# A change to a kernel

A Trainium2 kernel in raw Bass. Each change is traced through the code before it is run; then its result is given, and at the end why.

## The inputs

From the reference program:

~~~python
D_MODEL = 1024
BATCH = 1
SEQ = 256
DEPTH = 2
DEC_BATCH = 8
DEC_SEQ = 8
PAST_LEN = 2048
PAGE_SIZE = 128
POOL_GROUPS = 4
POOL_GROUP_DIM = 128
POOL_WIDTH = POOL_GROUPS * POOL_GROUP_DIM
POOL_WINDOWS = (2, 4, 8, 16)
POOL_BUF = max(POOL_WINDOWS) - 1
POOL_OUT_GROUP = D_MODEL // POOL_GROUPS
CONV_WIDTH = 512
CONV_KERNEL = 31
CONV_BUF = CONV_KERNEL - 1
DN_HEADS = 4
DN_DK = 128
DN_DV = 128
DN_QK = DN_HEADS * DN_DK
DN_V = DN_HEADS * DN_DV
QKV_WIDTH = 2 * DN_QK + DN_V
SHORT_KERNEL = 4
SHORT_BUF = SHORT_KERNEL - 1
CHUNK = 64
N_BRANCH = 3
POOL_OFF = 0
CONV_A_OFF = POOL_OFF + POOL_WIDTH
CONV_B_OFF = CONV_A_OFF + CONV_WIDTH
QKV_OFF = CONV_B_OFF + CONV_WIDTH
Z_OFF = QKV_OFF + QKV_WIDTH
DNA_OFF = Z_OFF + DN_V
DNB_OFF = DNA_OFF + DN_HEADS
GATE_OFF = DNB_OFF + DN_HEADS
IN_COLS = GATE_OFF + N_BRANCH * D_MODEL
D_FF = 2816
N_EXPERTS = 8
TOP_K = 2
D_FF_EXPERT = 1408
N_DENSE = (DEPTH + 1) // 2
N_MOE = DEPTH // 2
DEEPNORM_ALPHA = (2 * DEPTH) ** 0.25
~~~

The reference program's inputs, by name, type and shape:

~~~text
x_prompt: float32 [1, 256, 1024]
x_sample: float32 [8, 8, 1024]
state_pool: float32 [2, 8, 15, 512]
state_conv: float32 [2, 8, 30, 512]
state_qkv_conv: float32 [2, 8, 3, 1536]
state_delta: float32 [2, 8, 4, 128, 128]
w_in: float32 [2, 1024, 6664]
w_pool: float32 [2, 4, 128, 256]
pool_scale: float32 [2, 1024]
w_dw: float32 [2, 31, 512]
b_dw: float32 [2, 512]
conv_ln_g: float32 [2, 512]
conv_ln_b: float32 [2, 512]
w_conv_out: float32 [2, 512, 1024]
w_short: float32 [2, 4, 1536]
a_log: float32 [2, 4]
dt_bias: float32 [2, 4]
dn_norm_g: float32 [2, 128]
w_dn_out: float32 [2, 512, 1024]
w_out: float32 [2, 1024, 1024]
ln1_g: float32 [2, 1024]
ln1_b: float32 [2, 1024]
ffn_wg: float32 [1, 1024, 2816]
ffn_wu: float32 [1, 1024, 2816]
ffn_wd: float32 [1, 2816, 1024]
w_router: float32 [1, 1024, 8]
b_router: float32 [1, 8]
moe_wg: float32 [1, 8, 1024, 1408]
moe_wu: float32 [1, 8, 1024, 1408]
moe_wd: float32 [1, 8, 1408, 1024]
ln2_g: float32 [2, 1024]
ln2_b: float32 [2, 1024]
~~~

## The kernel

This version passes the check below. Parts that the changes do not touch are left out, as marked.

~~~python
import numpy as np
DEPTH, D, SEQ, NSEQ, TS = 2, 1024, 256, 8, 8
T = SEQ + NSEQ * TS
KT = D // 128
H = 4
CK, SK_, PB = 31, 4, 15
CB, SB = CK - 1, SK_ - 1
FT = 11
NE = 8
CAP = 128
ALPHA = (2 * DEPTH) ** 0.25
CHUNK = 64
# ... lines 13 to 50 left out
def build(nc, io):
# ... lines 52 to 57 left out
    with ctx:
# ... lines 59 to 86 left out
        (G, EXT) = lay(TOP, ("G", [128, 24, T], f32))
# ... lines 88 to 90 left out
        (qxp, qxs, qh, qT, kT, vT, Z, S, oT, tp, ts, TEMP) = lay(
            max(E1, E2), ("qxp", [128, 2, SB + SEQ], f32), ("qxs", [128, 2, NSEQ, SB + TS], f32),
            ("qh", [128, 12, NSEQ, SB], f32),
            ("qT", [128, H, T], f32), ("kT", [128, H, T], f32), ("vT", [128, H, T], f32), ("Z", [128, H, T], f32),
            ("S", [128, H, 128], f32), ("oT", [128, H, T], f32),
            ("tp", [128, 12, SB], f32), ("ts", [128, 12, NSEQ, SB], f32))
        (NT, YY, vb, kb, eg, aT, decT, dif, cacc, XX, T1, NN, kd, yb, E3) = lay(
            TEMP, *[(n, [128, H, 128], f32) for n in ("NT", "YY", "vb", "kb", "eg", "aT", "decT")],
# ... lines 99 to 101 left out
        gb, dec, uu, wT, vn, tt = XX, YY, XX, T1, NN, yb
# ... lines 103 to 166 left out
        dmm, d_act, d_dve = sem("dmm"), sem("d_act"), sem("d_dve")
        gb_made, dif_made, kdec_made, eg_made = sem("gb_made"), sem("dif_made"), sem("kdec_made"), sem("eg_made")
        arg_made, dec_made, x0_made, y0_made = sem("arg_made"), sem("dec_made"), sem("x0_made"), sem("y0_made")
        s_zero, rms_sq, rms_sum, rms_inv, o_made = sem("s_zero"), sem("rms_sq"), sem("rms_sum"), sem("rms_inv"), sem("o_made")
        vblk_made = sem("vblk_made")
        fraw_in = [sem(f"fraw_in{i}") for i in range(5)]
        f_hi, f_lo, f_done = sem("f_hi"), sem("f_lo"), sem("f_done")
        f_silu, f_uev, f_dev, f_h = sem("f_silu"), sem("f_uev"), sem("f_dev"), sem("f_h")
        f_hhi, f_hlo, acc_init = sem("f_hhi"), sem("f_hlo"), sem("acc_init")
        rt_done, rt_top, rt_exp, gx_made, gb_done, gb_copied = (
            sem("rt_done"), sem("rt_top"), sem("rt_exp"), sem("gx_made"), sem("gb_done"), sem("gb_copied"))
        xsum, asum, fsum, acc_summed = sem("xsum"), sem("asum"), sem("fsum"), sem("acc_summed")
        ab_made, ab_moved, rt_made, rt_moved = sem("ab_made"), sem("ab_moved"), sem("rt_made"), sem("rt_moved")
        pos_done, flag_made, gate_made = sem("pos_done"), sem("flag_made"), sem("gate_made")
        xt_mm, xt_act, xt_dve = sem("xt_mm"), sem("xt_act"), sem("xt_dve")
        m_raw = [sem(f"m_raw{i}") for i in range(MRAW)]
        m_hi, m_lo, m_done, m_up = sem("m_hi"), sem("m_lo"), sem("m_done"), sem("m_up")
        m_p, m_pt, m_ptc, m_gs, m_gsc, m_row = sem("m_p"), sem("m_pt"), sem("m_ptc"), sem("m_gs"), sem("m_gsc"), sem("m_row")
        tok_zero, tok_sum, tok_out = sem("tok_zero"), sem("tok_sum"), sem("tok_out")
        xg_in = [sem(f"xg_in{j}") for j in range(2)]
        m_g, m_xea, m_xev = sem("m_g"), sem("m_xea"), sem("m_xev")
        m_silu, m_h, m_t, m_thi, m_tlo = sem("m_silu"), sem("m_h"), sem("m_t"), sem("m_thi"), sem("m_tlo")
        m_yhi, m_ylo, m_sc, m_acc = sem("m_yhi"), sem("m_ylo"), sem("m_sc"), sem("m_acc")
        acc_ready = sem("acc_ready")
        block = ctx.enter_context(nc.Block())
        def rows(t):
            return 128 if t < 2 else 64
        def cols(t):
            return slice(128 * t, 128 * t + rows(t))
        def groups_of(u):
            return ["act"] if u < U_YP else ["act"] * 8 if u < U_YC else ["dve"] * 2 if u < U_WO else ["dve"]
        GROUPS = [k for u in range(NU) for k in groups_of(u)]
        FIRST = [sum(len(groups_of(v)) for v in range(u)) for u in range(NU)]
        def evicted(l, g):
            k = GROUPS[g]
            return (evict_act if k == "act" else evict_dve), l * GROUPS.count(k) + GROUPS[:g + 1].count(k)
        def bank_free(eng, l, g):
            n = l * len(GROUPS) + g - 4
            if n >= 0:
                eng.wait_ge(*evicted(*divmod(n, len(GROUPS))))
        def gbank(l, g):
# ... lines 208 to 228 stand in the diff
        PROD = [(t, n, e) for t in range(3) for n, e in products(t)]
        KINDS = [e for _, _, e in PROD]
        def number(l, t, name):
            return l * len(PROD) + [(a, b) for a, b, _ in PROD].index((t, name))
        def consumed(j):
            l, i = divmod(j, len(PROD))
            return (d_act if KINDS[i] == "act" else d_dve), l * KINDS.count(KINDS[i]) + KINDS[:i + 1].count(KINDS[i])
        def read(l, t, name):
            return consumed(number(l, t, name))
        def dbank(j):
            return PS[4 + j % 4]
        SPL, NSPL = {"d": 0, "c": 4, "o": 8, "m": 12, "x1": 20, "x2": 28}, 36
        def split(l, name, i):
            return 8 + l * NSPL + SPL[name] + i + 1
        def x_split(l):
            return 8 if l == 0 else split(l - 1, "x2", 7)
        LNT = [4, 8, 8]
        def ln_at(l, w):
            return l * sum(LNT) + sum(LNT[:w])
        def shifts(l, w):
            return 16 * l + 8 * (w - 1)
        def router_next(l, w):
            return (l, w) == (DEPTH - 1, 1)
        def sqs_at(l, w):
            return ln_at(l, w) - l - (w > 0)
        def conved(l, i):
            return tap_added, tap_at(l, i, CK - 1)
        def tap_at(l, i, k):
            return (4 * l + i) * CK + k + 1
        def e_range(l):
            return (0, 2) if l == 0 else (2, 2 + NE)
        def mwidth(i):
            return FUNIT if i < MG + MU else D
        def m_rest(n):
            return m_lo, n + 1
        def m_loaded(n):
            return m_raw[n % MRAW], (n // MRAW + 1) * 16
        XA0, XV0 = 6, 2
        def overflow(eng):
            eng.wait_ge(flag_made, 1)
            return eng.value_load(flag[0:1, 0:1], min_val=0, max_val=1) > 0
        STEPS = []
        def whole(u):
            return [("part", (u, p)) for p in range(4)] + [("unit", u)]
        for u in range(N_QKV):
            quarters = whole(u)
            STEPS += quarters[:2] + ([("ssq", u - 3)] if 3 <= u < 11 else []) + quarters[2:3]
            STEPS += ([("ab", 1)] if u == 5 else []) + quarters[3:]
            STEPS += ([("qact", u - 1)] if u else []) + [("qconv", u)]
            STEPS += [("ab", 0)] if u == 3 else []
            STEPS += [("root", 0)] if u == 10 else []
        fill = []
        for u in range(U_AB, U_YD - 2):
            if u == U_YP:
                fill += [("dsplit", 0), ("gap", 0), ("gap", 0)]
            if u == U_YC:
                fill += [("csplit", 0), ("gap", 0)]
            fill += whole(u)
            if U_AB <= u < U_POOL and (u - U_AB) % 2:
                fill += [("glu", (u - U_AB) // 2)]
        STEPS += [("qact", 11)] + fill[:8]
        fill = fill[8:]
        def pool_ops(i, part):
            return WINDOWS[i].bit_length() + (2 if part == 0 else 0)
        pools = [("pool", (i, part, s)) for i in range(4) for part in (1, 0) for s in range(pool_ops(i, part))]
        ptaps = [("ptap", (i, k)) for i in range(4) for k in range(CK)]
        LATE = 1.14
        WEIGHT = {"t": 1.93, "x": 0.08, "y": 1.51, "u": 0.88, "w": 0.72, "p": 0.42,
                  "k": 1.18, "v": 1.42, "A": 0.07, "n": 0.38, "s": 1.08}
        def weight(t, n):
            return WEIGHT.get(n[0], 1.0) * (LATE if t == 2 else 1.0)
        def ready(s):
# ... lines 301 to 306 stand in the diff
        queues = [(fill, len(fill), 0.0, total), (pools, len(pools), 14.0, early), (ptaps, len(ptaps), 5, early)]
        for t, n in CHAIN:
            STEPS += [("delta", (t, n))]
# ... lines 310 to 316 stand in the diff
        assert STEPS.index(("pool", (3, 0, 5))) < STEPS.index(("dsplit", 0))
        STEPS += [("delta", (2, "rs"))] + whole(U_YD - 2)
        for i in range(H):
            STEPS += [("delta", (2, f"b{i}")), ("rms", i)] + ([("osplit", i - 1)] if i else [])
        STEPS += [("osplit", H - 1)] + whole(U_YD - 1)
        for i in range(4):
            STEPS += whole(U_YD + i) + ([("mix", 2 * i - 2), ("mix", 2 * i - 1)] if i else [])
        STEPS += [("mix", 6), ("mix", 7)]
        for i in range(8):
            STEPS += ([("vblk", i // 2)] if i % 2 == 0 else []) + whole(U_WO + i) + [("delta", (2, f"s{i // 2}{i % 2}"))]
        STEPS += [("ln", 1)]
        @block.sync
        def _(sp):
            def load_block(l, b):
                n = l * NB + b
                if n >= 3:
                    m, c = divmod(n - 3, NB)
                    sp.wait_ge(w_lo, m * NU + min(2 * c + 2, NU))
                w = min(2, NU - 2 * b)
                sp.dma_start(raw[:, n % 3, 0:w, :], io["w_mix"][l, :, 2 * b:2 * b + w, :]).then_inc(raw_in[n % 3], 16)
            def load_experts(l):
                lo, hi = e_range(l)
                with sp.Fori(lo, hi) as e:
                    for i in range(FU):
                        sp.wait_ge(f_lo, e * FU + (i + 1))
                        k = KT if i < 2 * FT else FT
                        if l == 0:
                            o = i * UNIT if i < 2 * FT else 2 * FT * UNIT + (i - 2 * FT) * FUNIT
                            src = io["w_ffn"][bass.ds(e, 1), :, o:o + k * 128].rearrange("e p n -> p (e n)")
                            dst = fraw[:, i % 5, 0:k * 128]
                        else:
                            w = io["w_moe"][bass.ds(e - lo, 1)].rearrange("e p n -> p (e n)")
                            if i < 2 * FT:
                                o, n, c = (i % 2) * MG * FUNIT, FUNIT, i // 2
                            else:
                                o, n, c = (MG + MU) * FUNIT, D, i - 2 * FT
                            src = w[:, o:o + k * n].rearrange("p (k n) -> p k n", n=n)[:, :, 128 * c:128 * c + 128]
                            dst = fraw[:, i % 5, 0:k * 128].rearrange("p (k n) -> p k n", n=128)
                        sp.dma_start(dst, src).then_inc(fraw_in[i % 5], 16)
            sp.dma_start(X[:, 0:4, :], io["x"][:, 0:4, :]).then_inc(xa_in, 16)
            for l in range(DEPTH):
# ... lines 358 to 386 left out
                sp.wait_ge(*read(l, 1, "s1"))
                sp.dma_start(io["o_delta_p"][l], S[:, :, :]).then_inc(out_done, 16)
                for h in range(H):
                    sp.wait_ge(*read(l, 2, f"s{h}1"))
# ... lines 391 to 411 left out
        def _(pool):
# ... lines 413 to 427 left out
            def tap(l, i, k):
# ... lines 429 to 433 left out
                pool.tensor_tensor(cacc[:, i, :], cacc[:, i, :], G[:, 20 + n % 4, :], ALU.add).then_inc(tap_added, 1)
# ... lines 435 to 485 left out
        def _(act):
# ... lines 487 to 500 left out
            def unit(l, u):
# ... lines 502 to 521 left out
                elif u < U_POOL:
                    i = (u - U_AB) // 2
                    if (u - U_AB) % 2 == 0:
                        act.activation(cxp[:, i, CB:], pr, ACT.Copy, scale=0.5)
                        act.activation(cxs[:, i, :, CB:], sa, ACT.Copy, scale=0.5).then_inc(evict_act, 1)
                    else:
                        if i:
                            act.wait_ge(glu_done, l * 4 + i)
                        act.activation(std[:, :], bank[:, 0:T], ACT.Tanh, scale=0.5).then_inc(evict_act, 1)
# ... lines 531 to 533 left out
                elif u < U_G:
# ... lines 535 to 538 left out
                    act.activation(sq[:, i % 2, :], bank[:, 0:T], ACT.Tanh, scale=0.5).then_inc(evict_act, 1)
                else:
                    act.activation(G[:, u - U_G, :], bank[:, 0:T], ACT.Tanh, scale=0.5).then_inc(evict_act, 1)
            def part(l, u, p):
# ... lines 543 to 548 left out
                for m in (2 * p, 2 * p + 1):
# ... lines 550 to 553 left out
                    act.activation(yb[:, m % 2, :], gbank(l, g)[:, 0:T], ACT.Copy, scale=P(l, "pscale", m))\
                        .then_inc(evict_act, 1)
            def tap(l, i, k):
# ... lines 557 to 562 left out
                dst = cacc[:, i, :] if k == 0 else G[:, 20 + n % 4, :]
                kw = {"bias": P(l, "b_dw", i)} if k == 0 else {}
                f = ACT.Identity if k == 0 else ACT.Copy
                act.activation(dst[:, 0:SEQ], cxp[:, i, k:k + SEQ], f, scale=w, **kw)
                ins = act.activation(dst[:, SEQ:T].rearrange("p (b t) -> p b t", b=NSEQ), cxs[:, i, :, k:k + TS], f,
                                     scale=w, **kw)
# ... lines 569 to 574 left out
            def qact(l, i):
# ... lines 576 to 579 left out
                act.activation(yb[:, i % 2, :], dst, ACT.Tanh, scale=0.5).then_inc(qt_done, 1)
# ... lines 581 to 588 left out
            def ab_part(l, stage):
# ... lines 590 to 599 left out
                link(act.activation(tmp3[:, 1, :, :], tmp3[:, 1, :, :], ACT.Exp, scale=-1.0))
                act.activation(tmp3[:, 1, :, :], tmp3[:, 1, :, :], ACT.Ln, bias=1.0).then_inc(ab_act, 1)
                act.activation(tmp3[:, 2, 0, :], par[:, l, PAR["a_log"][0]:PAR["a_log"][0] + 4], ACT.Exp).then_inc(ab_act, 1)
                act.activation(sc[:, 1, :, :], ab[:, :, 4:8], ACT.Tanh, scale=0.5).then_inc(ab_act, 1)
            def ln(l, w):
# ... lines 605 to 614 left out
                act.activation(std[:, :], PS[7][:, 0:T], ACT.Sqrt, scale=1.0 / (128 * k),
# ... lines 616 to 618 left out
                        act.wait_ge(ln_norm, n0 + m + 1)
                        act.activation(X[:, m, :], X[:, m, :], ACT.Identity, bias=P(l, "ln2_b", m)).then_inc(aff_done, 1)
                    return
                if w == 1 and l == 0:
                    fhead(0, 0)
                    fhead(0, 1)
                elif w == 1:
                    mhead(0)
                    mhead(1)
                    return
                for m in range(k):
                    act.wait_ge(ln_norm, n0 + m + 1)
                    act.activation(Xh[:, m, :], X[:, m, :], ACT.Identity, bias=P(l, ("ln1_b", "ln2_b")[w - 1], m))\
                        .then_inc(split_hi, 1)
            def cnorm(l, stage):
                if stage == 1:
                    for m in range(4):
                        act.wait_ge(ln_norm, ln_at(l, 0) + m + 1)
                        act.activation(cacc[:, m, :], cacc[:, m, :], ACT.Identity, scale=P(l, "cg", m), bias=P(l, "cb", m))\
                            .then_inc(caff_done, 1)
                if stage == 2:
                    for m in range(4):
                        act.wait_ge(caff_done, l * 4 + m + 1)
                        if m < 2:
                            act.activation(sq[:, m, :], cacc[:, m, :], ACT.Tanh, scale=0.5).then_inc(csig, 1)
                if stage == 3:
                    for m in (2, 3):
                        act.wait_ge(csilu, l * 4 + m - 1)
                        act.activation(sq[:, m % 2, :], cacc[:, m, :], ACT.Tanh, scale=0.5).then_inc(csig, 1)
            def dsplit(l):
                act.wait_ge(unit_done, l * NU + U_YP)
                for i in range(4):
                    act.wait_ge(d_made, l * 8 + 2 * i + 2)
                    act.activation(Xh[:, 4 + i, :], dif[:, i, :], ACT.Copy).then_inc(split_hi, 1)
            def csplit(l):
                for m in range(4):
                    act.wait_ge(csilu, l * 4 + m + 1)
                    act.activation(Xh[:, m, :], cacc[:, m, :], ACT.Copy, scale=0.5).then_inc(split_hi, 1)
            def delta(l, t, name):
# ... lines 658 to 664 stand in the diff
                    act.wait_ge(z_done, 4 * (l + 1))
                    for m in range(4):
                        act.wait_ge(ln_cent, ln_at(l, 0) + m + 1)
                        if m >= 2:
                            act.wait_ge(ln_sqs, sqs_at(l, 0) + m - 1)
                        act.activation(sq[:, m % 2, :], cacc[:, m, :], ACT.Square).then_inc(ln_sq, 1)
                elif name == "cv":
                    act.activation(std[:, :], b[:, 0:T], ACT.Sqrt, scale=1.0 / 512, bias=1e-5).then_inc(inc, 1)
                elif name == "rs":
                    act.activation(std[0:8, :], b[0:8, 0:T], ACT.Sqrt, scale=1.0 / 128, bias=1e-6).then_inc(inc, 1)
                elif name == "gc":
                    act.activation(sc[0:r, 3:5, t, :], b[0:r, 0:8].rearrange("p (a h) -> p a h", a=2), ACT.Copy)
                    act.activation(sc[0:r, 5, t, :], b[0:r, 0:4], ACT.Exp)
                    if t:
                        act.wait_ge(*read(l, t - 1, "s1"))
                    act.activation(gs[:, :, :], b[:, 16:48].rearrange("p (h n) -> p h n", h=H), ACT.Exp).then_inc(inc, 1)
# ... lines 681 to 690 stand in the diff
                    if t < 2:
                        act.activation(uu[:, :, :], b4, ACT.Copy).then_inc(inc, 1)
                    else:
                        act.activation(uu[:, :, 0:r], b4, ACT.Copy).then_inc(inc, 1)
                elif name == "w":
                    act.activation(wT[:, :, 0:r], b4, ACT.Copy).then_inc(inc, 1)
                elif name == "v":
                    act.activation(vn[0:r, :, :], b[0:r, :].rearrange("p (h n) -> p h n", h=H), ACT.Copy).then_inc(inc, 1)
                elif name in ("o0", "o1"):
                    c0 = 128 * t + (64 if name == "o1" else 0)
                    act.activation(oT[:, :, c0:c0 + 64], b[:, 0:256].rearrange("p (h n) -> p h n", h=H), ACT.Copy)\
                        .then_inc(inc, 1)
                elif name == "o":
                    act.wait_ge(*read(l, 2, "o"))
                    act.wait_ge(*read(l, 1, "o1"))
                    act.wait_ge(csilu, 4 * (l + 1))
                    for h in range(H):
                        if h >= 2:
                            act.wait_ge(rms_sum, l * 2 + h - 1)
                        act.activation(sq[:, h % 2, :], oT[:, h, :], ACT.Square).then_inc(rms_sq, 1)
            def rms(l, h):
                act.wait_ge(o_made, l * 4 + h + 1)
                act.activation(Xh[:, 4 + h, :], oT[:, h, :], ACT.Copy).then_inc(split_hi, 1)
            def mix(l, m):
                act.wait_ge(mix_done, l * 8 + m + 1)
                act.activation(Mh[:, m, :], G[:, m, :], ACT.Copy).then_inc(split_hi, 1)
            def fhead(e, i):
                w = UNIT if i < 2 * FT else FUNIT
                act.wait_ge(fraw_in[i % 5], e * (FU // 5 * 16) + (i // 5 + 1) * 16)
                act.wait_ge(f_done, e * FU + (i + 1))
                act.activation(fh[:, i % 3, 0:w], fraw[:, i % 5, 0:w], ACT.Copy).then_inc(f_hi, 1)
            def ffn(l):
                lo, hi = e_range(l)
                def hhead(e, j):
                    if l == 0:
                        act.wait_ge(f_uev, e * FT + (2 + j + 1))
                    else:
                        act.wait_ge(f_h, (e - lo) * FT + (j + 1))
                    act.activation(Hh[:, j, :], hf[:, j % 2, :], ACT.Copy).then_inc(f_hhi, 1)
# ... lines 730 to 766 left out
            def experts():
# ... lines 768 to 774 left out
                act.activation(rk[:, 2], rk[:, 2], ACT.Exp).then_inc(rt_exp, 1)
# ... lines 776 to 785 left out
                def y_head(e):
# ... lines 787 to 789 left out
                    for c in range(2):
                        act.activation(yh[e % 2][:, 512 * c:512 * c + 512], PS[6 + c][:, :], ACT.Copy, scale=gslot[:, e:e + 1])\
# ... lines 792 to 869 left out
        def _(pe):
# ... lines 871 to 937 left out
            def ln(l, w):
                k, n0 = 8, ln_at(l, w)
                if w == 1:
                    pe.wait_ge(*read(l, 2, "s31"))
# ... lines 942 to 950 left out
            def delta(l, t, name):
                j, r = number(l, t, name), rows(t)
                if j % len(PROD) >= 4:
# ... lines 954 to 961 left out
                if name == "cm":
# ... lines 963 to 965 left out
                elif name == "cv":
# ... lines 967 to 983 left out
                elif name == "gc":
# ... lines 985 to 990 left out
                elif name == "R":
                    for h in heads:
                        ins = pe.matmul(out4(h, 128, r), gb[0:r, h, :], cum, start=True, stop=True)
                elif name in ("kt", "vt"):
                    if name == "kt":
                        pe.wait_ge(*read(l, 0, "n7"))
                        pe.wait_ge(qs_done, (l + 1) * 12)
                    src = kT if name == "kt" else vT
                    for h in heads:
                        ins = pe.transpose(out4(h, r, 128), src[:, h, cs], C("ident"))
                elif name == "G":
                    for h in heads:
                        ins = pe.matmul(out4(h, r, r), kT[:, h, cs], kT[:, h, cs], start=True, stop=True)
                elif name == "A":
                    pe.wait_ge(*read(l, 0, "n3"))
                    for h in heads:
                        ins = pe.matmul(out4(h, r, r), kT[:, h, cs], qT[:, h, cs], start=True, stop=True)
                elif name == "NT":
                    pe.wait_ge(*read(l, t, "G"))
                    for h in heads:
                        ins = pe.transpose(out4(h, r, r), NN[0:r, h, 0:r], C("ident", r)[:, 0:r])
                elif name[0] == "t" :
                    s = int(name[1])
                    if s == 1:
                        pe.wait_ge(x0_made, l * 3 + t + 1)
                        pe.wait_ge(*read(l, t, "NT"))
                    else:
                        pe.wait_ge(*read(l, t, f"x{s - 1}"))
                    for h in heads:
                        ins = pe.matmul(out4(h, r, r), NT[0:r, h, 0:r], XX[0:r, h, 0:r], start=True, stop=True)
                elif name[0] in "xy":
                    if name[1] == "1":
                        pe.wait_ge(y0_made, l * 3 + t + 1)
                    pe.wait_ge(*read(l, t, "t" + name[1]))
                    for h in heads:
                        a, c = (YY, T1) if name[0] == "x" else (T1, YY)
                        ins = pe.matmul(out4(h, r, r), a[0:r, h, 0:r], c[0:r, h, 0:r], start=True, stop=True)
                elif name == "u":
                    pe.wait_ge(*read(l, t, "y5" if t < 2 else "y2"))
                    for h in heads:
                        if t < 2:
                            ins = pe.matmul(out4(h, r, 128), YY[0:r, h, 0:r], vb[0:r, h, :], start=True, stop=True)
                        else:
                            ins = pe.matmul(out4(h, 128, r), vb[0:r, h, :], YY[0:r, h, 0:r], start=True, stop=True)
                elif name == "w":
                    for h in heads:
                        ins = pe.matmul(out4(h, 128, r), kb[0:r, h, :], YY[0:r, h, 0:r], start=True, stop=True)
                elif name in ("p0", "p1"):
                    c = int(name[1])
                    pe.wait_ge(*read(l, t, "w"))
                    if (t, c) == (0, 0):
                        pe.wait_ge(s_zero, l + 1)
                    else:
                        pe.wait_ge(*(read(l, t, "s0") if c else read(l, t - 1, "s1")))
                    for h in heads:
                        ins = pe.matmul(out4(h, 128, 128), wT[:, h, :], S[:, h, :], start=True, stop=True)
# ... lines 1047 to 1052 stand in the diff
                    for h in heads:
                        ins = pe.matmul(out4(h, 128, 64), vn[q, h, :], aT[q, h, q], start=False, stop=(h == H - 1),
                                        skip_group_check=True)
                elif name in ("s0", "s1"):
                    q = slice(64 * int(name[1]), 64 * int(name[1]) + 64)
                    for h in heads:
                        ins = pe.matmul(out4(h, 128, 128), kd[q, h, :], vn[q, h, :], start=True, stop=True)
                elif name == "p":
                    pe.wait_ge(*read(l, t, "w"))
                    pe.wait_ge(ss_in, 16 * (l + 1))
                    pe.wait_ge(*read(l, t, "A"))
                    for h in heads:
                        for i in range(NSEQ):
                            ins = pe.matmul(b[:, 16 * (8 * h + i):16 * (8 * h + i) + 16], Ss[:, h, i, :],
                                            wT[:, h, :].rearrange("p (a i n) -> p a i n", a=2, i=NSEQ)[:, :, i, :],
                                            start=True, stop=True)
                elif name == "v":
                    pe.wait_ge(*read(l, t, "p"))
                    for h in heads:
                        ins = pe.transpose(out4(h, r, 128), uu[:, h, 0:r], C("ident"))
                elif name == "o":
                    pe.wait_ge(*read(l, t, "v"))
                    for h in heads:
                        ins = pe.matmul(out4(h, 128, 64), vn[0:64, h, :], aT[0:64, h, 0:64], start=True, stop=True)
                else:
                    h, half = int(name[1]), int(name[2])
                    if half == 0:
                        pe.wait_ge(vblk_made, l * 4 + h + 1)
                    ins = pe.matmul(b[:, :], kd[0:64, h, :], vblk[:, 4 * half:4 * half + 4, :], start=True, stop=True)
                ins.then_inc(dmm, 1)
            def router(l):
                eight(wrt, PS[6], shifts(l, 2) - KT, rt_made)
                for q in range(6):
                    t, half = divmod(q, 2)
                    for k in range(4):
                        ins = pe.transpose(PS[q][0:rows(t), 128 * k:128 * k + 128], X[:, 4 * half + k, cols(t)], C("ident"))
                    ins.then_inc(xt_mm, 1)
                    if q == 1:
                        router_tokens()
# ... lines 1092 to 1292 left out
        def _(dve):
# ... lines 1294 to 1433 left out
            def cnorm(l, stage):
                n0 = ln_at(l, 0)
                if stage == 0:
                    dve.wait_ge(*read(l, 2, "cv"))
# ... lines 1438 to 1457 left out
            def decays_along(l, t):
                r = rows(t)
                dve.wait_ge(ab_dve, 2 * l + 2)
                if t:
                    dve.wait_ge(*read(l, t - 1, "p1"))
                dve.tensor_copy(gb[0:r, :, :], along(sc[0:r, 0, t, :], 128)).then_inc(gb_made, 1)
            def delta(l, t, name):
                j, r = number(l, t, name), rows(t)
                b = dbank(j)
                n4 = {"kt": 128, "vt": 128, "p0": 128, "p1": 128, "s0": 128, "s1": 128}.get(name, r)
                b4 = b[:, 0:4 * n4].rearrange("p (h n) -> p h n", h=H)
                p = "s" if t == 2 else "p"
                inc = consumed(j)[0]
                if dict(products(t))[name] == "dve" and name != "A":
                    dve.wait_ge(dmm, j + 1)
                def scal(i):
                    return sc[0:r, i, t, :]
                def lev(s, n="lev"):
                    o = CON[n][0] + 128 * s
                    return over(con[0:r, o:o + r], H)
                if name[0] == "n":
                    i = int(name[1])
                    dst = (qT if i < 4 else kT)[:, i % 4, :]
                    dve.wait_ge(qs_done, l * 12 + i + 1)
                    dve.scalar_tensor_tensor(out=dst, in0=dst, scalar=128 ** -0.5 if i < 4 else 1.0, in1=b[:, 0:T],
                                             op0=ALU.mult, op1=ALU.mult).then_inc(inc, 1)
                elif name == "rs":
                    dve.wait_ge(*read(l, t, "rs"))
                    dve.reciprocal(rstd[0:8, :], std[0:8, :]).then_inc(rms_inv, 1)
                elif name[0] == "b":
                    h = int(name[1])
                    dve.wait_ge(*read(l, 2, "o"))
                    dve.scalar_tensor_tensor(out=oT[:, h, :], in0=oT[:, h, :], scalar=P(l, "dn_g"), in1=b[:, 0:T],
                                             op0=ALU.mult, op1=ALU.mult).then_inc(inc, 1)
                elif name == "cm":
                    for m in range(4):
                        dve.wait_ge(*conved(l, m))
                        ins = dve.scalar_tensor_tensor(out=cacc[:, m, :], in0=b[:, 0:T], scalar=-1.0 / 512,
                                                       in1=cacc[:, m, :], op0=ALU.mult, op1=ALU.add)
                        if m < 3:
                            ins.then_inc(ln_cent, 1)
                    link(ins)
# ... lines 1500 to 1514 stand in the diff
                    dve.tensor_tensor(kb[0:r, :, :], b4[0:r], along(scal(6), 128), ALU.mult)
                    dve.tensor_tensor(kd[0:r, :, :], b4[0:r], along(scal(7), 128), ALU.mult).then_inc(inc, 1)
                elif name == "vt":
                    dve.tensor_tensor(vb[0:r, :, :], b4[0:r], along(scal(2), 128), ALU.mult).then_inc(inc, 1)
                    dve.wait_ge(dec_made, l * 3 + t + 1)
                    link(dve.scalar_tensor_tensor(out=dec[0:r, :, 0:r], in0=dec[0:r, :, 0:r], scalar=-1.0,
                                                  in1=over(C("strict_" + p, r), H), op0=ALU.mult, op1=ALU.mult))
                    link(dve.tensor_tensor(dec[0:r, :, 0:r], dec[0:r, :, 0:r], along(scal(1), r), ALU.mult))
                elif name == "G":
                    dve.tensor_tensor(NN[0:r, :, 0:r], b4[0:r], dec[0:r, :, 0:r], ALU.mult).then_inc(inc, 1)
                    dve.wait_ge(*read(l, t, "G"))
                    link(dve.tensor_tensor(XX[0:r, :, 0:r], NN[0:r, :, 0:r], lev(0), ALU.mult))
# ... lines 1527 to 1532 stand in the diff
                    dve.tensor_tensor(dst, qT[:, :, cols(t)], eg[:, :, 0:r], ALU.mult)
                    dve.wait_ge(dmm, j + 1)
                    dve.tensor_tensor(aT[0:r, :, 0:r], b4[0:r], decT[0:r, :, 0:r], ALU.mult).then_inc(inc, 1)
                elif name == "NT":
                    dve.wait_ge(*read(l, t, "NT"))
                    link(dve.tensor_tensor(YY[0:r, :, 0:r], NT[0:r, :, 0:r], lev(0, "lev0t"), ALU.mult))
                    dve.tensor_tensor(YY[0:r, :, 0:r], YY[0:r, :, 0:r], over(C("ident", r)[:, 0:r], H), ALU.add)\
                        .then_inc(y0_made, 1)
                elif name[0] == "t":
                    dve.tensor_tensor(T1[0:r, :, 0:r], b4[0:r], lev(int(name[1])), ALU.mult).then_inc(inc, 1)
                elif name[0] in "xy":
                    m = XX if name[0] == "x" else YY
                    s = int(name[1])
                    if s == 1:
                        dve.wait_ge(x0_made if name[0] == "x" else y0_made, l * 3 + t + 1)
                    elif name[0] == "y":
                        dve.wait_ge(*read(l, t, f"y{s - 1}"))
                    dve.tensor_tensor(m[0:r, :, 0:r], m[0:r, :, 0:r], b4[0:r], ALU.add).then_inc(inc, 1)
                elif name in ("p0", "p1"):
                    q = slice(64 * int(name[1]), 64 * int(name[1]) + 64)
                    dve.wait_ge(*read(l, t, "u"))
                    dve.tensor_tensor(vn[q, :, :], uu[q, :, :], b4[q], ALU.subtract).then_inc(inc, 1)
                elif name == "o1":
                    decays_along(l, t + 1)
                elif name in ("s0", "s1"):
                    c = int(name[1])
                    for h in range(H):
                        ins = dve.scalar_tensor_tensor(out=S[:, h, :], in0=S[:, h, :], scalar=gs[:, h, c:c + 1],
                                                       in1=b4[:, h, :], op0=ALU.mult, op1=ALU.add)
                    ins.then_inc(inc, 1)
                    dve.wait_ge(*read(l, t, name))
                elif name == "p":
                    dve.wait_ge(*read(l, t, "u"))
                    both = b[:, :].rearrange("p (h i a n) -> p h i a n", h=H, i=NSEQ, a=2)
                    at = [a.rearrange("p h (i n) -> p h i n", i=NSEQ) for a in (uu[:, :, 0:r], oT[:, :, cols(t)])]
                    dve.tensor_copy(at[1], both[:, :, :, 1, :])
                    dve.tensor_tensor(at[0], at[0], both[:, :, :, 0, :], ALU.subtract).then_inc(inc, 1)
                elif name == "o":
                    dve.wait_ge(*read(l, t, "p"))
                    dve.tensor_tensor(oT[:, :, cols(t)], oT[:, :, cols(t)], b4, ALU.add).then_inc(inc, 1)
                elif name == "v":
                    dve.wait_ge(*read(l, t, "v"))
                elif name[0] == "s":
                    h, half = int(name[1]), int(name[2])
                    q = slice(4 * half, 4 * half + 4)
                    dve.tensor_tensor(Ss[:, h, q, :], Ss[:, h, q, :], b[:, :].rearrange("p (n d) -> p n d", n=4), ALU.add)\
                        .then_inc(inc, 1)
            def vblk_of(l, h):
                dve.wait_ge(dmm, number(l, 2, f"s{h}0"))
# ... lines 1582 to 1584 left out
            def rms(l, h):
                dve.wait_ge(*read(l, 2, f"b{h}"))
# ... lines 1587 to 1600 left out
            def part(l, u, p):
# ... lines 1602 to 1605 left out
                for m in (2 * p, 2 * p + 1):
                    dve.wait_ge(*evicted(l, FIRST[U_YP] + m))
                    dve.scalar_tensor_tensor(out=G[:, m, :], in0=G[:, m, :], scalar=1.0, in1=yb[:, m % 2, :],
                                             op0=ALU.add, op1=ALU.mult).then_inc(yp_done, 1)
            def branch(l, u, gate0, last_branch):
# ... lines 1611 to 1613 left out
                for i in range(2):
                    g = FIRST[u] + i
                    m = 2 * (u - (U_YD if last_branch else U_YC)) + i
                    dve.scalar_tensor_tensor(out=tt[:, i, :], in0=G[:, gate0 + m, :], scalar=1.0, in1=gbank(l, g)[:, 0:T],
                                             op0=ALU.add, op1=ALU.mult).then_inc(evict_dve, 1)
                    dve.wait_ge(*evicted(l, g))
                    ins = dve.tensor_tensor(G[:, m, :], G[:, m, :], tt[:, i, :], ALU.add)
# ... lines 1621 to 1624 left out
            def mix(l, m):
                dve.wait_ge(split_hi, split(l, "m", m))
                dve.tensor_tensor(Ml[:, m, :], G[:, m, :], Mh[:, m, :].bitcast(f32), ALU.subtract).then_inc(split_lo, 1)
# ... lines 1628 to 1770 left out
                            if c < 2:
                                dve.wait_ge(m_up, 2 * e + c + 1)
                            else:
                                dve.wait_ge(m_done, e * MN + MG + MU)
                            w = min(512, FUNIT - 512 * c)
                            s = slice(512 * c, 512 * c + w)
                            dve.tensor_tensor(sg1[:, s], sg1[:, s], PS[3 + c][:, 0:w], ALU.mult).then_inc(m_h, 1)
                        for c in range(3):
                            if c == 1:
                                mlo(n + 3)
                            k = min(4, FT - 4 * c)
                            dve.wait_ge(m_thi, e * 3 + (c + 1))
                            dve.tensor_tensor(hTl[:, 4 * c:4 * c + k, :],
                                              PS[3 + c][:, 0:128 * k].rearrange("p (k n) -> p k n", k=k),
                                              hTh[:, 4 * c:4 * c + k, :].bitcast(f32), ALU.subtract).then_inc(m_tlo, 1)
                        if e < NE - 2:
                            turned(e, 0)
                            turned(e, 1)
                y_rest(NE - 1)
                for m in range(8):
                    add(NE // 2 - 1, m)
                dve.wait_ge(m_acc, 4 * NE)
            for m in range(KT):
                dve.wait_ge(split_hi, m + 1)
                dve.tensor_tensor(Xl[:, m, :], X[:, m, :], Xh[:, m, :].bitcast(f32), ALU.subtract).then_inc(split_lo, 1)
                if m % 4 == 3:
                    wrest(m // 4)
            dve.wait_ge(par_in, 16)
            for l in range(DEPTH):
                for kind, x in STEPS:
                    if kind == "part":
                        part(l, *x)
                    elif kind == "unit":
                        unit(l, x)
                    elif kind == "qconv":
                        qconv(l, x)
                    elif kind == "qact":
                        qact(l, x)
                    elif kind == "glu":
# ... lines 1810 to 1815 stand in the diff
                        pool(l, *x)
                    elif kind == "cnorm":
                        cnorm(l, x)
                    elif kind == "dsplit":
                        dsplit(l)
                    elif kind == "csplit":
                        csplit(l)
                    elif kind == "ln":
                        ln(l, x)
                    elif kind == "delta":
                        if x == (0, "gc"):
                            if l:
                                dve.wait_ge(out_done, l * NOUT * 16)
                            dve.memset(S[:, :, :], 0.0).then_inc(s_zero, 1)
                        delta(l, *x)
                    elif kind == "osplit":
                        osplit(l, x)
                    elif kind == "vblk":
                        vblk_of(l, x)
                    elif kind == "rms":
                        rms(l, x)
                    elif kind == "mix":
                        mix(l, x)
                if l == 0:
                    acc_start(l)
                    ffn(l)
                else:
                    router(l)
                    experts(l)
                    with dve.If(overflow(dve)):
                        dve.wait_ge(asum, 2 * (KT - 1))
                        acc_start(l)
                        for m in range(KT):
                            dve.wait_ge(split_hi, split(l, "x1", m))
                            dve.tensor_tensor(Xl[:, m, :], X[:, m, :], Xh[:, m, :].bitcast(f32), ALU.subtract)\
                                .then_inc(split_lo, 1)
                        gates_everywhere()
                        ffn(l)
                dve.sem_inc(acc_ready, 1)
# ... lines 1855 to 1878 left out
    put("before", np.tile((np.arange(NE)[None, :] < np.arange(NE)[:, None]).astype(np.float32).ravel(), (128, 1)))
# ... lines 1880 to 1956 left out
~~~

## The check

Each version is built for the chip and then run in the instruction-level simulator with its race detector on. The run must end, and the outputs must be finite and agree with the reference within bounds. A version can fail by a data race, a semaphore race, a deadlock, NaN or inf, wrong values, a read of memory that it has not written, or a refusal by the build. The simulator fills memory that was never written with NaN and refuses most reads of bytes that still belong to an earlier tile.

## Change 1, to the kernel above

~~~diff
--- before.py
+++ after.py
@@ -208,21 +208,21 @@
             return PS[(l * len(GROUPS) + g) % 4]
         def products(t):
             n = [[(f"n{i}", "dve")] if t == 0 else [] for i in range(8)]
-            out = n[4] + n[5] + [("gc", "act"), ("R", "dve")] + n[6] + n[7] + [("kt", "dve"), ("vt", "dve"), ("G", "dve"), ("NT", "act")]
+            out = [("gc", "act"), ("R", "act")] + n[4] + n[5] + n[6] + n[7]
+            out += [("kt", "dve"), ("vt", "dve")] + ([("cm", "dve")] if t == 2 else []) + [("G", "dve"), ("NT", "act")]
             if t == 2:
-                out = out[:4] + [("cm", "dve")] + out[4:] + [("cv", "act")]
+                out += [("cv", "act")]
             top = 5 if t < 2 else 2
             for s in range(1, top + 1):
                 out += [(f"t{s}", "dve")] + (n[0] if s == 1 else n[3] if s == 2 else [])
                 out += ([(f"x{s}", "dve")] if s < top else []) + (n[1] if s == 1 else [])
                 out += [(f"y{s}", "dve")] + (n[2] if s == 1 else [])
-                out += [("A", "dve")] if s == 2 else []
             if t < 2:
-                out += [("u", "act"), ("w", "act")]
+                out += [("u", "act"), ("A", "dve"), ("w", "act")]
                 for c in range(2):
                     out += [(f"p{c}", "dve"), (f"o{c}", "act"), (f"s{c}", "dve")]
             else:
-                out += [("u", "act"), ("w", "act"), ("p", "dve"), ("v", "act"), ("o", "dve")]
+                out += [("u", "act"), ("A", "dve"), ("w", "act"), ("p", "dve"), ("v", "act"), ("o", "dve")]
                 out += [("rs", "act")] + [(f"b{h}", "dve") for h in range(H)]
                 out += [(f"s{h}{b}", "dve") for h in range(H) for b in range(2)]
             return out
@@ -301,6 +301,7 @@
             if s[0] == "pool":
                 return ("unit", U_POOL + s[1][0]) in STEPS
             return s[1][1] > 0 or ("glu", s[1][0]) in STEPS
+        PRODUCTS = [((t, n), e) for t, n, e in PROD]
         CHAIN = [(t, n) for t, n, _ in PROD if n != "rs" and not (t == 2 and n[0] in "bs")]
         total, done = sum(weight(t, n) for t, n in CHAIN), 0.0
         early = sum(weight(t, n) for t, n in CHAIN if t < 2)
@@ -310,7 +311,10 @@
             if t == 2 and n in ("cv", "t1", "y1", "t2"):
                 STEPS += [("cnorm", ("cv", "t1", "y1", "t2").index(n))]
             done += weight(t, n)
+            act_next = CHAIN.index((t, n)) + 1 < len(CHAIN) and dict(PRODUCTS)[CHAIN[CHAIN.index((t, n)) + 1]] == "act"
             for todo, count, lo, hi in queues:
+                if todo is ptaps and act_next:
+                    continue
                 while todo and count - len(todo) < count * (done - lo) / (hi - lo) and (todo is fill or ready(todo[0])):
                     STEPS += [todo.pop(0)]
         assert not fill and not pools and not ptaps
@@ -658,7 +662,7 @@
                 j, r = number(l, t, name), rows(t)
                 b = dbank(j)
                 b4 = b[:, 0:4 * r].rearrange("p (h n) -> p h n", h=H)
-                if dict(products(t)).get(name) == "act" or name == "R":
+                if dict(products(t)).get(name) == "act":
                     act.wait_ge(dmm, j + 1)
                 inc = consumed(j)[0]
                 if name == "cm":
@@ -681,10 +685,10 @@
                     act.wait_ge(dif_made, l * 3 + t + 1)
                     act.activation(sc[0:r, 7, t, :], sc[0:r, 7, t, :], ACT.Exp).then_inc(kdec_made, 1)
                 elif name == "R":
-                    act.activation(eg[:, :, 0:r], b4, ACT.Exp).then_inc(eg_made, 1)
                     act.wait_ge(arg_made, l * 3 + t + 1)
-                    act.activation(dec[0:r, :, 0:r], dec[0:r, :, 0:r], ACT.Exp, scale=-1.0)
-                    act.activation(decT[0:r, :, 0:r], decT[0:r, :, 0:r], ACT.Exp).then_inc(dec_made, 1)
+                    act.activation(dec[0:r, :, 0:r], dec[0:r, :, 0:r], ACT.Exp, scale=-1.0).then_inc(dec_made, 1)
+                    act.activation(eg[:, :, 0:r], b4, ACT.Exp).then_inc(inc, 1)
+                    act.activation(decT[0:r, :, 0:r], decT[0:r, :, 0:r], ACT.Exp).then_inc(eg_made, 1)
                 elif name == "NT":
                     act.activation(NT[0:r, :, 0:r], b4[0:r], ACT.Copy).then_inc(inc, 1)
                 elif name == "u":
@@ -1047,6 +1051,7 @@
                 elif name in ("o0", "o1"):
                     c = int(name[1])
                     q = slice(64 * c, 64 * c + 64)
+                    pe.wait_ge(*read(l, t, "A"))
                     for h in heads:
                         pe.matmul(out4(h, 128, 64), S[:, h, :], eg[:, h, q], start=(h == 0), stop=False, skip_group_check=True)
                     pe.wait_ge(*read(l, t, f"p{c}"))
@@ -1500,15 +1505,13 @@
                     dve.sem_inc(ln_cent, 1)
                     dve.sem_inc(inc, 1)
                 elif name == "gc":
-                    if t == 0:
-                        decays_along(l, 0)
                     dve.wait_ge(*read(l, t, "gc"))
                     dve.tensor_tensor(scal(7), scal(4), scal(3), ALU.subtract).then_inc(dif_made, 1)
                     link(dve.tensor_tensor(scal(6), scal(1), scal(5), ALU.mult))
                 elif name == "R":
-                    dve.wait_ge(eg_made, l * 3 + t + 1)
+                    dve.wait_ge(dmm, j + 1)
                     link(dve.tensor_tensor(decT[0:r, :, 0:r], b4[0:r], along(scal(3), r), ALU.subtract))
-                    dve.tensor_scalar(dec[0:r, :, 0:r], decT[0:r, :, 0:r], 0.0, None, ALU.max).then_inc(inc, 1)
+                    dve.tensor_scalar(dec[0:r, :, 0:r], decT[0:r, :, 0:r], 0.0, None, ALU.max)
                     dve.tensor_scalar(decT[0:r, :, 0:r], decT[0:r, :, 0:r], 0.0, None, ALU.min).then_inc(arg_made, 1)
                 elif name == "kt":
                     dve.wait_ge(kdec_made, l * 3 + t + 1)
@@ -1527,6 +1530,7 @@
                     dve.tensor_tensor(XX[0:r, :, 0:r], XX[0:r, :, 0:r], over(C("ident", r)[:, 0:r], H), ALU.add)\
                         .then_inc(x0_made, 1)
                 elif name == "A":
+                    dve.wait_ge(eg_made, l * 3 + t + 1)
                     link(dve.tensor_tensor(decT[0:r, :, 0:r], decT[0:r, :, 0:r], over(C("cum_" + p, r), H), ALU.mult))
                     dve.wait_ge(*read(l, 0, "n3"))
                     dst = eg[:, :, :] if t < 2 else wT[:, :, 64:128]
@@ -1810,6 +1814,7 @@
                         glu(l, x)
                     elif (kind, x) == ("ab", 1):
                         ab_part(l)
+                        decays_along(l, 0)
                     elif kind == "root":
                         root(l)
                     elif kind == "pool":
~~~

### Trace

1. The hunks, in order.
 - `products`: gc and R go ahead of n4..n7, R becomes an "act" product, cm keeps its place after vt, and A moves from after y2 to after u. This touches bank numbers, `d_act` and `d_dve`.
 - `PRODUCTS` is added. The `ptaps` queue is skipped where the next product is "act".
 - ACT `delta`: the guard is simplified. In R, `dec` is first (`dec_made`), `eg` second (`inc`), `decT` third (`eg_made`).
 - PE o0/o1 gain `pe.wait_ge(*read(l, t, "A"))`.
 - DVE gc loses `decays_along(l, 0)`. DVE R waits `dmm` and drops its `inc`.
 - DVE A waits `eg_made`.
 - DVE at `("ab", 1)` calls `decays_along(l, 0)`, which writes `gb`, that is `XX`.

2. Counting. `consumed(j)` derives both engine and count from `KINDS`. R is now "act", so `inc` is `d_act`. ACT increments it once, on `eg`, and DVE no longer increments for R. A keeps "dve" and increments on `aT`. In t=0 the order gc, R, n4, n5 gives R number 1, and ACT's second product increment is R, after gc. At l=1 the base is `KINDS.count`, also derived. Counts agree. `name != "A"` still leaves A out of the early `dmm` wait, and DVE R, no longer covered by the "dve" test, has its own `dve.wait_ge(dmm, j + 1)`.

3. Do ACT and DVE meet in the bank of R? DVE reads `b4` in the subtract, which is linked, then does max and min, the last raising `arg_made`. ACT waits for `arg_made` before any of its three activations, and only the `eg` one reads `b4`. So DVE's read precedes ACT's. PE reuses the bank at j+4 after `consumed(j)`, raised by ACT's `eg`, which follows both reads. The Trainium skill's PSUM page makes a same-bank overlap of two engines an error, reads included; the `arg_made` wait keeps them apart.

4. `dec` is `YY`. DVE writes it in R of t+1 once R's matmul is done. `dmm` is raised in PE order, and the TensorE page says matmuls complete in program order, so u and w of t, the last PE readers of `YY`, are finished. ACT's exp raises `dec_made` (l*3+t+1: 1, 2, 3, then 4, 5, 6), and DVE vt waits for it. Max and min both precede `arg_made` on the strict FIFO of DVE. This closes.

5. `decT` and `eg`. ACT raises `eg_made` on the last activation, `decT`; the FIFO places `eg` before it. DVE waits for that value in A before touching either. In-place use of `eg` for t<2: DVE writes `eg*qT`, PE o0 reads it after `read(l, t, "A")`, now explicit. The old `eg` is read by o1 of t-1, and ACT overwrites it only after `dmm` for R, a later PE product. `aT` is overwritten at t+1 after `dmm` of that A, also later than o1. For t=2 `dst` is `wT[:, :, 64:128]`; ACT writes columns 0..63, and PE p waits for both w and A. `wT` is `T1`: the t=2 chain uses only columns 0..63 of it, and p1 of t=1 is done. PE o waits v, which waits p, which waits A.

6. Can the moved A deadlock? Around it the t<2 order is y5, u, A, w, p0, o0. PE A needs n3 of t=0 and the bank of j-4. DVE A comes before p0 in its stream, and its waits are `eg_made` (ACT R, much earlier) and `dmm`. PE o0 waits for A, which waits for nothing later. At the turn t to t+1: DVE o1 makes `gb` after p1, then s1; ACT gc waits s1; PE R follows with `gb`; DVE R waits only `dmm`; ACT R waits `arg_made`. No cycle.

7. The early `gb` write. `decays_along(l, 0)` waits `ab_dve >= 2*l + 2`. The DVE loop has `ab_part` in the branch directly above it, so those increments precede if DVE raises the semaphore there; the body is left out. `along(sc[0:r, 0, t, :])` then reads what it read before. `gb_made` still counts once per (l, t), in order 0, 1, 2. Layer 0's `uu` in `XX` is last read by the t=2 transpose v, for which DVE itself waited. The overlay of the expert buffers over `XX` is left out; no printed QKV-phase line uses `XX` (`qact` uses `yb`).

8. Are the taps placed in time for cm? Weights give 33.83 for t=0 and 30.79 for t=1, so `early` is 64.62. At (1, s1) the next product is (2, gc), "act": skipped. At (2, gc) the next is R, "act": skipped. At (2, R) the next is kt, "dve": `done` is about 66.9, past hi, so all ready taps drain, before cm in `STEPS`. `not ptaps` holds, and DVE cm's `conved` waits are met by earlier ACT steps.

9. Taps use `G[:, 20 + n % 4, :]` as scratch; gate units fill G up to 23. Do late taps pass a gate unit? `total` is about 87.5, so at (2, R) roughly 76 % of `fill` is out. With the gate units numbered by G block, gate 20 is an estimated 80 % in, depending on left-out unit constants. Since fill is popped before taps in the same step, the margin is about ten steps. Narrow, but on the right side. The pools queue is untouched, so the dsplit assertion sees nothing new beyond a weight order change.

10. First four products: banks formerly of n4, n5, gc, R now belong to gc, R, n4, n5. PE skips the j-4 branch there. Whether these banks are still read by `root` or `ab` work then rests on left-out PE lines 954 to 961 and 985 to 990. n4..n7 still precede kt, which waits n7 and `qs_done`; S is still zeroed at (0, "gc").

11. Weighing. No printed line yields a certain fault. The riskiest new access is ACT reading R's bank next to DVE, closed by `act.wait_ge(arg_made, l * 3 + t + 1)`; in-place `eg` is closed by the added A wait on PE. Remaining doubt is the opening banks in step 10 and the early `gb` buffer. The forecast is a pass.

Verdict before the run: it passes the check (chance of passing: 72 in 100).

### Result

The version passed the check. It also gave the right result on a Trainium2 chip.

## Why change 1 passed

A near version failed with a data race:

~~~text
RaceCondition: Single-core race (core 0)
READ(eg_94) without proper synchronization with prior op WRITE(eg_94) which is DVE instruction #212, but this READ is only synchronized with DVE instructions through #207.
Prior Instruction I-16125 : DVE TensorTensor wait:S[d_dve]>=15 out=[dt.float32@eg_94_set:[[512, 128], [1, 512]]] in=[dt.float32@qT_82_set:[[1280, 128], [320, 4], [1, 128]], dt.float32@eg_94_set:[[512, 128], [1, 512]]] op=AluOpType.mult 
[cut]
~~~

From that version to this one:

~~~diff
--- before.py
+++ after.py
@@ -1052,4 +1052,5 @@
                     c = int(name[1])
                     q = slice(64 * c, 64 * c + 64)
+                    pe.wait_ge(*read(l, t, "A"))
                     for h in heads:
                         pe.matmul(out4(h, 128, 64), S[:, h, :], eg[:, h, q], start=(h == 0), stop=False, skip_group_check=True)
~~~

The change could most easily have broken at `eg`. For t<2, DVE's product A rewrites it in place: `dst = eg[:, :, :]`, then `dve.tensor_tensor(dst, qT[:, :, cols(t)], eg[:, :, 0:r], ALU.mult)`. PE's o0 then reads `eg[:, h, q]`.

In the old order A followed y2. PE's u waited for y5, a later `d_dve` count, so everything after u was covered. With A moved behind u, y5 no longer covers it. Product w is consumed by ACT, and o0's first matmuls stand before `pe.wait_ge(*read(l, t, f"p{c}"))`. The added `pe.wait_ge(*read(l, t, "A"))` closes this. A's count is raised on the `aT` write, which DVE issues after the `eg` write.

The near version differs only by that line. Its message names a READ of `eg_94` against DVE #212, a TensorTensor mult of `qT_82` and `eg_94` into `eg_94`, covered only through #207. Its `S[d_dve]>=15` equals `read(0, 0, "n3")` recounted, which is A's own wait. The message does not print the reader. In the printed code the only reads of `eg` outside DVE are the `S`/`eg` matmuls of PE's o0 and o1. The one added wait stands directly before them, and the version with it passed.

The deciding rule, that a consumer on another engine must be synchronized past the write, here by a wait on a count that includes it, comes from the message and the code.

The trace in hindsight. The forecast was right. Step 5 decided it: it named the in-place `eg` write and the new wait in o0, though not why y5 had covered A before.

Step 6 is false in "its waits are `eg_made` (ACT R, much earlier) and `dmm`". DVE A also has `dve.wait_ge(*read(l, 0, "n3"))`, count 15 in layer 0. That product comes earlier, so no cycle arises.

The sums of step 8 recount: 33.83, 30.79, 64.62, 66.90. Its "met by earlier ACT steps" names the wrong engine: `conved` waits on `tap_added` for the last tap, which the Pool's add into `cacc` raises. That add belongs to the same earlier tap step, so the conclusion stands. Steps 7 and 10 rested on left-out lines; step 9's "about ten steps" was a guess. The pass settles in the simulator the early `gb` write, the opening banks and the late taps. The chip run gave the right result.

To carry over. When a product moves later in a chain, find which later count used to cover its write for readers on another engine. Check that every reader now waits for it before its first access, not only before its second group of matmuls.
